# A change to a kernel

A Trainium2 kernel in Tile for eight cores. Each change is traced through the code before it is run; then its result is given, and at the end why.

## The inputs

From the reference program:

~~~python
D_MODEL = 1024
BATCH = 1
SEQ = 1024
DEPTH = 1
HEAD_DIM = 64
NA_HEADS = 8
NA_WIDTH = NA_HEADS * HEAD_DIM
NA_KH = 8
NA_KW = 16
GRID_W = 64
SWA_Q_HEADS = 8
SWA_KV_HEADS = 2
SWA_WIDTH = SWA_Q_HEADS * HEAD_DIM
SWA_KV_WIDTH = SWA_KV_HEADS * HEAD_DIM
SWA_WINDOW = 128
SWA_BLOCK = 128
ROPE_THETA = 10000.0
MIX_WIDTH = NA_WIDTH + SWA_WIDTH
LN_EPS = 1e-5
MASK_VALUE = -1e30
SECTION_WIDTHS = (NA_WIDTH, NA_WIDTH, NA_WIDTH, NA_WIDTH, SWA_WIDTH, SWA_KV_WIDTH, SWA_KV_WIDTH, SWA_WIDTH)
IN_WIDTH = sum(SECTION_WIDTHS)
SPLIT_POINTS = tuple(sum(SECTION_WIDTHS[:i + 1]) for i in range(len(SECTION_WIDTHS) - 1))
DEEPNORM_ALPHA = (2.0 * DEPTH) ** 0.25
DEEPNORM_BETA = (8.0 * DEPTH) ** -0.25
kernel_name = "hymba_natten_swa_deepnorm_encoder"
_drawn_inputs = setup_float32
def setup_float32(seed: int = 0) -> dict:
    key = jax.random.key(0)
    k_x, k_in, k_rpb, k_sink, k_out, k_g, k_b = jax.random.split(key, 7)
    x = jax.random.normal(k_x, (BATCH, SEQ, D_MODEL), jnp.float32)
    col_scale = jnp.concatenate([
        jnp.ones((2 * NA_WIDTH,), jnp.float32),
        jnp.full((NA_WIDTH,), DEEPNORM_BETA, jnp.float32),
        jnp.ones((NA_WIDTH + SWA_WIDTH + SWA_KV_WIDTH,), jnp.float32),
        jnp.full((SWA_KV_WIDTH,), DEEPNORM_BETA, jnp.float32),
        jnp.ones((SWA_WIDTH,), jnp.float32),
    ])
    w_in = jax.random.normal(k_in, (DEPTH, D_MODEL, IN_WIDTH), jnp.float32) * (D_MODEL ** -0.5) * col_scale
    rel_pos_bias = 0.02 * jax.random.normal(k_rpb, (DEPTH, NA_HEADS, 2 * NA_KH - 1, 2 * NA_KW - 1), jnp.float32)
    sink_logits = 0.5 * jax.random.normal(k_sink, (DEPTH, SWA_Q_HEADS), jnp.float32)
    w_out = jax.random.normal(k_out, (DEPTH, MIX_WIDTH, D_MODEL), jnp.float32) * (MIX_WIDTH ** -0.5) * DEEPNORM_BETA
    ln_gain = 1.0 + 0.02 * jax.random.normal(k_g, (DEPTH, D_MODEL), jnp.float32)
    ln_bias = 0.02 * jax.random.normal(k_b, (DEPTH, D_MODEL), jnp.float32)
    return {"x": x, "w_in": w_in, "rel_pos_bias": rel_pos_bias, "sink_logits": sink_logits,
            "w_out": w_out, "ln_gain": ln_gain, "ln_bias": ln_bias}
def setup_float32(seed=0):
    import zlib
    import numpy as np
    out = dict(_drawn_inputs(seed))
    spreads = {}
    factors = {'rel_pos_bias': 64.0, 'sink_logits': 64.0, 'ln_gain': 7.316, 'ln_bias': 7.415}
    for name, (base, spread) in spreads.items():
        noise = np.random.default_rng([zlib.crc32(name.encode()), seed]).standard_normal(out[name].shape)
        drawn = base * np.exp(spread * noise) if base else spread * noise
        out[name] = __import__('jax').numpy.asarray(drawn.astype(out[name].dtype))
    for name, factor in factors.items():
        out[name] = (out[name] * factor).astype(out[name].dtype)
    return out
def setup_inputs():
    return {k: jnp.asarray(v).astype(jnp.bfloat16) for k, v in setup_float32(0).items()}
~~~

## The kernel

This version passes the check below.

~~~python
import ml_dtypes
import numpy as np
from concourse import mybir, bass
from concourse.libnrt import ArmIdentity
from concourse.kernels.custom_comms.operand import get_peer_info
PA = {ArmIdentity(k, n=128).logical: ArmIdentity(k, n=128).pa for k in range(128)}
DT = mybir.dt.bfloat16
F32 = mybir.dt.float32
ACTF = mybir.ActivationFunctionType
OP = mybir.AluOpType
ALPHA = 2.0 ** 0.25
NEG = -1e30
KS = [0, 8, 24, 40]
KWID = [24, 32, 32, 24]
def input_shard_spec():
    return {
        "x": (None, ("core_a", "core_b", "hbm"), None),
        "rel_pos_bias": (None, ("core_a", "core_b", "hbm"), None, None),
        "sink_logits": (None, ("core_a", "core_b", "hbm")),
    }
def bf(a):
    return np.ascontiguousarray(np.asarray(a, np.float32)).astype(ml_dtypes.bfloat16)
def edge_masks():
    rm = np.full((128, 2, 12), NEG, np.float32)
    cms = []
    for p in range(128):
        for h in range(2):
            r0 = min(max(8 * h + p // 16 - 4, 0), 8)
            for kr in range(12):
                if r0 <= kr + 4 * h < r0 + 8:
                    rm[p, h, kr] = 0.0
    for b in (0, 1, 3):
        m = np.full((128, KWID[b]), NEG, np.float32)
        for p in range(128):
            c0 = min(max(16 * b + p % 16 - 8, 0), 48)
            for j in range(KWID[b]):
                if c0 <= KS[b] + j < c0 + 16:
                    m[p, j] = 0.0
        cms.append(m)
    return np.concatenate([rm.reshape(128, 24)] + cms, 1)
def swa_mask():
    q = np.arange(128)[:, None]
    j = np.arange(128)[None, :]
    prev = np.where(j >= q, 0.0, NEG)
    nxt = np.where(j <= q, 0.0, NEG)
    return np.concatenate([prev, np.zeros((128, 128)), nxt], 1)
def rope_tables():
    inv = 10000.0 ** (-np.arange(0, 64, 2) / 64.0)
    ang = inv[:, None] * np.arange(1024)[None, :]
    cos, sin = np.cos(ang), np.sin(ang)
    return np.concatenate([cos, cos], 0), np.concatenate([sin, sin], 0)
def rot_matrix():
    m = np.zeros((64, 64), np.float32)
    for d in range(32):
        m[d + 32, d] = -1.0
        m[d, d + 32] = 1.0
    return m
def consts():
    rot = rot_matrix()
    eye = np.eye(64, dtype=np.float32)
    cols = [np.concatenate([rot, rot], 0)]
    for mat in (eye, rot):
        for h in range(2):
            m = np.zeros((128, 128), np.float32)
            m[64 * h:64 * h + 64, 0:64] = mat
            m[64 * h:64 * h + 64, 64:128] = mat
            cols.append(m)
    cols.append(swa_mask())
    return np.concatenate(cols, 1)
def kernel(tc, ins, outs):
    nc = tc.nc
    x, w, wo = ins["x"], ins["w_in"], ins["w_out"]
    out = outs[0]
    cosv, sinv = rope_tables()
    cpack = consts()
    NCP = cpack.shape[1]
    c_em = nc.inline_tensor(bf(edge_masks()), name="c_em")
    c_pack = nc.inline_tensor(bf(cpack), name="c_pack")
    c_qtab = nc.inline_tensor(bf(np.concatenate([sinv, cosv], 0)), name="c_qtab")
    kt = np.zeros((128, 8, 256), np.float32)
    for r in range(8):
        kt[:, r, 0:128] = np.tile(cosv[:, r * 128:(r + 1) * 128], (2, 1))
        kt[:, r, 128:256] = np.tile(sinv[:, r * 128:(r + 1) * 128], (2, 1))
    c_ktab = nc.inline_tensor(bf(kt.reshape(128, 2048)), name="c_ktab")
    c_zero = nc.inline_tensor(bf(np.zeros((1, 264))), name="c_zero")
    kk, mm = np.arange(128)[:, None], np.arange(128)[None, :]
    comb = np.concatenate([(kk % 64 == mm % 64) / 1024.0, (kk % 32 == mm % 32) / 1024.0, np.full((128, 128), 1e-5 / 128)], 1)
    c_comb = nc.inline_tensor(comb.astype(np.float32), name="c_comb")
    scr = nc.dram_tensor("rpb_scr", [1, 768], DT)
    with tc.sbuf_pool(name="sb", bufs=1) as sb, tc.sbuf_pool(name="wk", bufs=4) as wk, \
            tc.psum_pool(name="pa", bufs=4) as pa_, tc.psum_pool(name="pb", bufs=2) as pb_, \
            tc.psum_pool(name="pc", bufs=2) as pc_, tc.manual_schedule():
        S = lambda shape, name, d=DT: sb.tile(shape, d, name=name)
        xn = [S([128, 512], f"xn{i}") for i in range(2)]
        em = S([128, 104], "em")
        cp = S([128, NCP], "cp")
        wt = [S([128, 8, 128], f"w{i}") for i in range(3)]
        wkv = S([128, 8, 256], "wkv")
        qtab = S([128, 1024], "qtab")
        ktab = S([128, 256], "ktab")
        combT = S([128, 384], "combT", F32)
        sink = S([128, 1], "sink")
        nsink = S([128, 1], "nsink", F32)
        rpbT = S([128, 512], "rpbT")
        wos = S([128, 8, 1024], "wos")
        PH = [(0, 2), (2, 1), (3, 1)]
        TK = [32 * n for _, n in PH]
        FC = [256 * n for _, n in PH]
        xres = [S([128, FC[i]], f"xres{i}") for i in range(3)]
        gbt = [S([128, 2, 512], "gb0"), S([128, 2, 256], "gb1")]
        mine = [S([128, 256], f"mine{p}") for p in range(4)]
        xTp = [S([128, 8, 256], f"xT{p}") for p in range(4)]
        kvs = S([128, 8, 192], "kvs")
        kvr = S([128, 8, 256], "kvr")
        mix = [S([128, 8, TK[i]], f"mix{i}") for i in range(3)]
        rcv = [S([128, 8, TK[i]], f"rcv{i}") for i in range(3)]
        zo = [S([128, FC[i]], f"zo{i}") for i in range(3)]
        gat = [S([128, 8, FC[i]], f"gat{i}") for i in range(3)]
        warm = S([128, 512], "warm")
        qT = S([128, 1024], "qT")
        qP = S([128, 1024], "qP")
        qS = S([128, 1024], "qS")
        kT = S([128, 1024], "kT")
        th = S([128, 1024], "th")
        G = S([128, 1024], "G")
        vE = S([128, 8, 128], "vE")
        vM = S([128, 8, 128], "vM")
        nsw = [S([128, 392], f"nsw{i}", F32) for i in range(4)]
        nc.sync.dma_start(out=xn[0][:], in_=x[0, :, 0:512])
        nc.sync.dma_start(out=xn[1][:], in_=x[0, :, 512:1024])
        pid = nc.sync.partition_id()
        pida = nc.scalar.partition_id()
        ident = S([128, 128], "ident")
        ones = S([128, 128], "ones")
        nc.gpsimd.memset(ones[:], 1.0)
        nc.gpsimd.affine_select(ident[:], ones[:], [[-1, 128]], OP.is_equal, 0.0, base=0, channel_multiplier=1)
        def wload(eng, pd, i, hf):
            c = [(0, 2048), (512, 1024), (1536, 2816)][i][hf]
            eng.dma_start(out=wt[i][:, :, hf * 64:(hf + 1) * 64],
                          in_=w[0, :, bass.ds(pd * 64 + c, 64)].rearrange("(k p) c -> p k c", p=128))
        for i in range(2):
            for hf in range(2):
                wload(nc.scalar, pida, i, hf)
        z_ap = scr[0:1, 0:1]
        nc.sync.dma_start(out=bass.AP(z_ap.tensor, z_ap.offset, [[597, 2], [1, 132]]),
                          in_=c_zero[0:1, 0:264].rearrange("o (a b) -> (o a) b", a=2))
        r_ap = ins["rel_pos_bias"][0, 0, 14:15, 0:1]
        with nc.allow_non_contiguous_dma(reason="small reversed table"):
            nc.sync.dma_start(out=scr[0, 132:597].rearrange("(a b) -> b a", b=31),
                              in_=bass.AP(r_ap.tensor, r_ap.offset, [[1, 31], [-31, 15]]))
        nc.sync.dma_start(out=em[:], in_=c_em[:])
        nc.sync.dma_start(out=sink[:], in_=ins["sink_logits"][0:1, 0:1].partition_broadcast(128))
        nc.sync.dma_start(out=wkv[:], in_=w[0, :, 2560:2816].rearrange("(k p) c -> p k c", p=128))
        s_ap = scr[0:1, 15:16]
        nc.sync.dma_start(out=rpbT[:, 0:497],
                          in_=bass.AP(s_ap.tensor, s_ap.offset, [[31, 8], [-1, 16], [1, 497]]))
        nc.sync.dma_start(out=ktab[:], in_=c_ktab[:, bass.ds(pid * 256, 256)])
        nc.sync.dma_start(out=cp[:], in_=c_pack[:])
        for hf in range(2):
            wload(nc.sync, pid, 2, hf)
        nc.sync.dma_start(out=qtab[:], in_=c_qtab[:])
        rotm = cp[64:128, 0:64]
        dup = [cp[:, 64 + 128 * i:192 + 128 * i] for i in range(4)]
        swm = cp[:, 576:960]
        RM = [em[:, 12 * h:12 + 12 * h] for h in range(2)]
        CM = {0: em[:, 24:48], 1: em[:, 48:80], 3: em[:, 80:104]}
        with tc.collective(replica_groups=[list(range(8))],
                           shared_outs=[t[:] for t in xTp] + [kvr[:, :, 64:256]] + [t[:] for t in rcv + gat], sems=11) as cc:
            sems = cc.sems
            nc.vector.memset(warm[:], 0.0)
            mhalf = S([128, 1], "mhalf", F32)
            def warmup(n):
                wps = pa_.tile([128, 512], F32, name="s")
                for _ in range(n):
                    nc.tensor.matmul(wps[:], warm[:, 0:128], warm[:], start=True, stop=True)
            warmup(4)
            for p2 in range(2):
                tp = pb_.tile([128, 1024], DT, name="tp")
                for k in range(4):
                    nc.tensor.transpose(tp[:, k * 128:(k + 1) * 128], xn[p2][:, k * 128:(k + 1) * 128], ident[:])
                for q in range(2):
                    nc.vector.tensor_copy(mine[2 * p2 + q][:], tp[:, q * 256:(q + 1) * 256])
            for p in range(4):
                inc = cc.remote_dma_broadcast_einops(xTp[p][:], mine[p][:], remote_sem=sems[p], repeat="R p f -> S p R f")
                if p == 0:
                    nc.gpsimd.memset(vE[:], 0.0)
                    nc.gpsimd.memset(vM[:], 0.0)
            nc.gpsimd.memset(qP[64:128, :], 0.0)
            nc.gpsimd.memset(mhalf[:], -0.5)
            nc.gpsimd.memset(kvr[:, :, 0:64], 0.0)
            for p in range(4):
                cc.wait_inc(sems[p], inc, acquire=[xTp[p][:]])
            warmup(8)
            def xTk(k, h):
                return xTp[k // 2][:, 4 * h:4 * h + 4, (k % 2) * 128:(k % 2) * 128 + 128]
            Bt = {}
            T1h = S([128, 2, 12, 32], "T1h")
            for h in range(2):
                st = (15 - (4 if h == 0 else 0)) * 31
                v = rpbT[:, st:st + 1]
                tv = bass.AP(v.tensor, v.offset, [v.ap[0], [-31, 12], [1, 32]])
                nc.vector.tensor_tensor(T1h[:, h], tv, RM[h].unsqueeze(2).broadcast_to([128, 12, 32]), OP.add)
            for h in range(2):
                for b in (0, 1, 3):
                    W = KWID[b]
                    j0 = 8 if b == 0 else 0
                    t = S([128, 12 * W], f"B{h}{b}")
                    nc.vector.tensor_tensor(t[:].rearrange("p (m j) -> p m j", j=W), T1h[:, h, :, j0:j0 + W],
                                            CM[b].unsqueeze(1).broadcast_to([128, 12, W]), OP.add)
                    Bt[(h, b)] = t
                Bt[(h, 2)] = Bt[(h, 1)]
            nc.vector.tensor_scalar(nsink[:], sink[:], -1.0, None, OP.mult)
            for i in range(4):
                nc.vector.tensor_copy(nsw[i][:, 384:385], nsink[:])
            kv_ = {}
            def kvproj():
                pkv = kv_["p"] = pb_.tile([128, 512], F32, name="tp")
                mk = lambda k: mine[k // 2][:, (k % 2) * 128:(k % 2) * 128 + 128]
                for k in range(8):
                    nc.tensor.matmul(pkv[:, 0:128], wkv[:, k, 0:128], mk(k), start=k == 0, stop=k == 7)
                for k in range(8):
                    nc.tensor.matmul(pkv[:, 128:256], mk(k), wkv[:, k, 128:256], start=k == 0, stop=k == 7)
                kb = kv_["kb"] = S([128, 128], "kb")
                nc.vector.tensor_copy(kb[:], pkv[:, 0:128])
                nc.scalar.copy(kvs[:, :, 0:64].rearrange("p (h g) c -> p h g c", g=4),
                               pkv[:, 128:256].rearrange("p (h c) -> p h c", h=2).unsqueeze(2).broadcast_to([128, 2, 4, 64]))
            def kvrope():
                kb = kv_["kb"]
                pr = pb_.tile([128, 512], F32, name="tp")
                for i in range(4):
                    nc.tensor.matmul(pr[:, i * 128:(i + 1) * 128], dup[i], kb[:], start=True, stop=True)
                k1 = S([128, 512], "k1")
                nc.vector.tensor_tensor(k1[:].rearrange("p (t h c) -> p t h c", t=2, h=2), pr[:].rearrange("p (t h c) -> p t h c", t=2, h=2),
                                        ktab[:].rearrange("p (t c) -> p t c", t=2).unsqueeze(2).broadcast_to([128, 2, 2, 128]), OP.mult)
                for h in range(2):
                    nc.vector.tensor_tensor(kvs[:, 4 * h:4 * h + 4, 64:192],
                                            k1[:, h * 128:(h + 1) * 128].unsqueeze(1).broadcast_to([128, 4, 128]),
                                            k1[:, 256 + h * 128:256 + (h + 1) * 128].unsqueeze(1).broadcast_to([128, 4, 128]), OP.add)
                inc = cc.remote_dma_broadcast_einops(kvr[:, :, 64:256], kvs[:], remote_sem=sems[10], rearrange="R p s f -> s p R f")
                cc.wait_inc(sems[10], inc, acquire=[kvr[:, :, 64:256]])
                loads()
            ps = [pa_.tile([128, 512], F32, name="s") for _ in range(3)] + [pc_.tile([128, 512], F32, name="o")]
            for p in range(4):
                for t in range(2):
                    for k in (2 * p, 2 * p + 1):
                        for h in range(2):
                            nc.tensor.matmul(ps[2 * t + h][:], wt[t][:, k, :], xTk(k, h), start=k == 0, stop=k == 7)
            H = [slice(0, 512), slice(512, 1024)]
            def qperm(hh):
                nc.vector.tensor_copy(qP[0:64, :].rearrange("p (b h r c) -> p h r b c", b=4, h=2, r=8)[:, hh],
                                      qT[0:64, H[hh]].rearrange("p (r b c) -> p r b c", b=4, r=8))
            def loads():
                nc.vector.tensor_copy(wos[0:1, 0, 0:1], kvs[0:1, 7, 64:65])
                for hf in range(2):
                    nc.sync.dma_start(out=wos[hf * 64:(hf + 1) * 64, :, :],
                                      in_=wo[0, hf * 512:(hf + 1) * 512, :].rearrange("(r p) f -> p r f", p=64))
                with nc.allow_non_contiguous_dma(reason="row groups"):
                    for i, (b0, nb) in enumerate(PH):
                        ng = 4 // nb
                        for cg in range(ng):
                            for rr in range(2):
                                p0 = cg * TK[i] + rr * 16 * nb
                                nc.sync.dma_start(out=xres[i][p0:p0 + 16 * nb, :],
                                                  in_=x[0, rr * 64 + 16 * b0:rr * 64 + 16 * b0 + 16 * nb, cg * FC[i]:(cg + 1) * FC[i]])
                    for t, ng in ((0, 2), (1, 4)):
                        f = 1024 // ng
                        for j, nm in enumerate(("ln_gain", "ln_bias")):
                            for cg in range(ng):
                                nc.sync.dma_start(out=gbt[t][cg * (128 // ng):(cg + 1) * (128 // ng), j, :],
                                                  in_=ins[nm][0:1, cg * f:(cg + 1) * f].partition_broadcast(128 // ng))
                nc.sync.dma_start(out=combT[:], in_=c_comb[:])
            vch = {}
            def vstrip(s):
                t = sb.tile([128, 16 * KWID[s]], DT, name=f"vS{s}")
                nc.gpsimd.tensor_copy(t[64:128, :].rearrange("p (r c) -> p r c", c=KWID[s]),
                                      kT[64:128, :].rearrange("p (r c) -> p r c", c=64)[:, :, KS[s]:KS[s] + KWID[s]])
                return t
            nc.scalar.activation(qT[:, H[0]], ps[0][:], ACTF.Copy, scale=0.125)
            nc.scalar.activation(qT[:, H[1]], ps[1][:], ACTF.Copy, scale=0.125)
            qperm(0)
            qperm(1)
            nc.vector.tensor_copy(kT[:, H[0]], ps[2][:])
            nc.scalar.copy(kT[:, H[1]], ps[3][:])
            kvproj()
            vst = {s: vstrip(s) for s in (0, 3, 1, 2)}
            def vtrans(pair):
                tp = pb_.tile([128, 1024], DT, name="tp")
                rows = 4 * KWID[pair[0]]
                dst = vE if rows == 96 else vM
                for si, s in enumerate(pair):
                    for rc in range(4):
                        o = si * 4 + rc
                        nc.tensor.transpose(tp[0:rows, o * 64:o * 64 + 64], vst[s][64:128, rc * rows:(rc + 1) * rows],
                                            ident[64:128, 64:128])
                        vch[(s, rc)] = dst[0:rows, o, :]
                nc.vector.tensor_copy(dst[0:rows, :, 0:64], tp[0:rows, 0:512].rearrange("p (o c) -> p o c", c=64))
            zp = {}
            def zproj(h, ks):
                def f():
                    if h not in zp:
                        zp[h] = pa_.tile([128, 512], F32, name="s")
                    pz = zp[h]
                    for k in ks:
                        nc.tensor.matmul(pz[:], wt[2][:, k, :], xTk(k, h), start=k == 0, stop=k == 7)
                return f
            def ztanh(h):
                nc.scalar.activation(th[:, H[h]], zp[h][:], ACTF.Tanh, scale=0.5)
            def zgate(h):
                nc.vector.scalar_tensor_tensor(G[:, H[h]], th[:, H[h]], 1.0, zp[h][:], OP.add, OP.mult)
            def qrope(h):
                rp = pa_.tile([128, 512], F32, name="s")
                nc.tensor.matmul(rp[0:64, :], rotm, qT[64:128, H[h]], start=True, stop=True)
                nc.vector.tensor_tensor(qS[0:64, H[h]], rp[0:64, :], qtab[0:64, H[h]], OP.mult)
            def qcos(h):
                nc.vector.tensor_tensor(qS[64:128, H[h]], qT[64:128, H[h]], qtab[64:128, H[h]], OP.mult)
            kg = kT[:].rearrange("p (r c) -> p r c", c=64)
            blocks = [("n", b, hh) for b in (0, 1, 2) for hh in range(2)] + [("w", n) for n in range(8)] \
                + [("n", 3, hh) for hh in range(2)]
            po = {}
            st_ = {}
            def get_po():
                if not po:
                    for hh in range(2):
                        po[hh] = pc_.tile([128, 512], F32, name="o")
                        nc.tensor.matmul(po[hh][:], warm[:, 0:128], warm[:], start=True, stop=False, skip_group_check=True)
                return po
            def do_S(i):
                bl = blocks[i]
                d = st_[i] = {}
                sp = pa_.tile([128, 512], F32, name="s")
                d["s"] = sp
                if bl[0] == "n":
                    _, b, hh = bl
                    n = 12 * KWID[b]
                    nc.tensor.matmul(sp[:, 0:n], qP[:, b * 256 + hh * 128:b * 256 + hh * 128 + 128],
                                     kg[:, 4 * hh:4 * hh + 12, KS[b]:KS[b] + KWID[b]], start=True, stop=True)
                    d["n"], d["bias"], d["chunks"] = n, Bt[(hh, b)][:], [(b, hh + c) for c in range(3)]
                    d["cw"] = 4 * KWID[b]
                else:
                    nb = bl[1]
                    lo, hi = max(nb - 1, 0), min(nb + 2, 8)
                    n = (hi - lo) * 128
                    nc.tensor.matmul(sp[:, 0:n], qS[:, nb * 128:(nb + 1) * 128], kvr[:, lo:hi, 128:256], start=True, stop=True)
                    m0 = 128 if nb == 0 else 0
                    d["n"], d["bias"], d["chunks"] = n, swm[:, m0:m0 + n], [("w", c) for c in range(lo, hi)]
                    d["cw"] = 128
            def do_ttr(i):
                d = st_[i]
                n = d["n"]
                mx = d["mx"] = wk.tile([128, 4], F32, name="mx")
                if blocks[i][0] == "w":
                    ns = nsw[i % 4]
                    lo, hi = 384 - n, 385
                    nc.vector.tensor_tensor_reduce(ns[:, lo:384], d["s"][:, 0:n], d["bias"], -1.0, nsink[:, 0:1], OP.add, OP.min, mx[:, 0:1])
                else:
                    ns = wk.tile([128, 384], F32, name="nsn")
                    lo, hi = 0, n
                    nc.vector.tensor_tensor_reduce(ns[:, 0:n], d["s"][:, 0:n], d["bias"], -1.0, 1e38, OP.add, OP.min, mx[:, 0:1])
                P = d["P"] = wk.tile([128, 400], DT, name="P")
                nc.scalar.activation(P[:, 0:hi - lo], ns[:, lo:hi], ACTF.Exp, bias=mx[:, 0:1], scale=-1.0, accum_out=mx[:, 1:2])
            def do_norm(i):
                d = st_[i]
                mx, P, n = d["mx"], d["P"], d["n"]
                nc.vector.reciprocal(mx[:, 2:3], mx[:, 1:2])
                nc.gpsimd.tensor_scalar(P[:, 0:n], P[:, 0:n], mx[:, 2:3], 0.5, OP.mult, OP.mult)
            def do_T(i):
                d = st_[i]
                P, cw, nch = d["P"], d["cw"], len(d["chunks"])
                pt = pb_.tile([128, 1024], DT, name="tp")
                for c in range(nch):
                    nc.tensor.transpose(pt[0:cw, c * 128:(c + 1) * 128], P[:, c * cw:(c + 1) * cw], ident[:])
                PT = d["PT"] = wk.tile([128, 384], DT, name="PT")
                eng = nc.vector.tensor_copy if i % 3 == 0 else nc.scalar.copy
                eng(PT[0:cw, 0:nch * 128], pt[0:cw, 0:nch * 128])
            first = {}
            def do_PV(i):
                d = st_[i]
                bl = blocks[i]
                cw, nch, PT = d["cw"], len(d["chunks"]), d["PT"]
                pos = get_po()
                if bl[0] == "n":
                    _, b, hh = bl
                    o = pos[hh][:].rearrange("p (r c) -> p r c", c=64)[:, :, 16 * b:16 * b + 16]
                    st0 = b < 2
                    lh = [vch[c] for c in d["chunks"]]
                else:
                    nb = bl[1]
                    pg = pos[nb // 4][:].rearrange("p (r c) -> p r c", c=64)
                    lh = [kvr[:, c[1], 0:128] for c in d["chunks"]]
                    r2 = 2 * (nb % 4)
                    for half in range(2):
                        o = pg[:, r2:r2 + 2, 32 * half:32 * half + 32]
                        for c in range(nch):
                            nc.tensor.matmul(o, lh[c], PT[0:cw, c * 128:(c + 1) * 128].rearrange("p (r c) -> p r c", c=64)[:, :, 32 * half:32 * half + 32],
                                             start=False, stop=False, skip_group_check=True)
                    return
                for c in range(nch):
                    nc.tensor.matmul(o, lh[c], PT[0:cw, c * 128:(c + 1) * 128], start=False, stop=False,
                                     skip_group_check=True)
            Gg = G[:].rearrange("p (r c) -> p r c", c=64)
            def gate(i):
                b0, nb = PH[i]
                for hh in range(2):
                    cs = slice(16 * b0, 16 * (b0 + nb))
                    pog = po[hh][:].rearrange("p (r c) -> p r c", c=64)
                    nc.vector.tensor_tensor(mix[i][:].rearrange("p s (rr c) -> p (s rr) c", rr=2)[:, 8 * hh:8 * hh + 8, :],
                                            pog[:, :, cs], Gg[:, 8 * hh:8 * hh + 8, cs], OP.mult)
                inc = cc.remote_dma_broadcast_einops(rcv[i][:], mix[i][:], remote_sem=sems[4 + i], rearrange="R p s f -> s p R f")
                cc.wait_inc(sems[4 + i], inc, acquire=[rcv[i][:]])
            pys = {}
            def op(i):
                py = pys[i] = pa_.tile([128, 512], F32, name="s")
                tk, fc = TK[i], FC[i]
                for R in range(8):
                    for cg in range(1024 // fc):
                        nc.tensor.matmul(py[cg * tk:(cg + 1) * tk, 0:fc], rcv[i][:, R, :], wos[:, R, cg * fc:(cg + 1) * fc],
                                         start=R == 0, stop=R == 7, skip_group_check=True, tile_position=(0, cg * tk))
            onec = S([128, 1], "onec", F32)
            nc.gpsimd.memset(onec[:], 1.0)
            def lnorm(i):
                py, fc = pys[i], FC[i]
                cm = combT[:, 0:128] if fc == 512 else combT[:, 128:256]
                gb = gbt[0] if fc == 512 else gbt[1]
                r = S([128, fc], f"r{i}", F32)
                sq = S([128, fc], f"sq{i}", F32)
                st = S([128, 8], f"st{i}", F32)
                nc.vector.scalar_tensor_tensor(r[:], xres[i][:], ALPHA, py[:, 0:fc], OP.mult, OP.add, accum_out=st[:, 0:1])
                nc.scalar.activation(sq[:], r[:], ACTF.Square, accum_out=st[:, 1:2])
                pst = pa_.tile([128, 512], F32, name="s")
                nc.tensor.matmul(pst[:, 0:2], cm, st[:, 0:2], start=True, stop=False, skip_group_check=True)
                nc.tensor.matmul(pst[:, 1:2], combT[:, 256:384], onec[:], start=False, stop=True, skip_group_check=True)
                nc.vector.tensor_copy(st[:, 2:4], pst[:, 0:2])
                nc.vector.scalar_tensor_tensor(st[:, 5:6], st[:, 2:3], st[:, 2:3], st[:, 3:4], OP.mult, OP.subtract, reverse1=True)
                nc.gpsimd.tensor_tensor(st[:, 6:7], st[:, 5:6], mhalf[:], OP.pow)
                nc.vector.scalar_tensor_tensor(r[:], r[:], st[:, 2:3], gb[:, 0, :], OP.subtract, OP.mult)
                nc.vector.scalar_tensor_tensor(zo[i][:], r[:], st[:, 6:7], gb[:, 1, :], OP.mult, OP.add)
            def gather(i):
                for arm in tc.SwitchCoreId([mybir.EngineType.Pool], n=128):
                    me = arm.logical % 8
                    base = arm.logical - me
                    pa = PA[base]
                    peer = get_peer_info(arm.pa, pa)
                    cc.remote_dma(gat[i][:, me, :], zo[i][:], remote_sem=sems[7 + i], pid=pa.pnc, routing_id=pa.rid,
                                  dma_engine_mask=peer.peer_dma_mask)
                    if me == 0:
                        cc.wait_inc(sems[7 + i], sum(bin(get_peer_info(PA[base + k], pa).peer_dma_mask).count("1") for k in range(8)),
                                    acquire=[gat[i][:]])
            def steps(lo, hi, extra):
                for t in range(lo, hi):
                    if t + 1 < len(blocks) and t + 1 not in st_:
                        do_S(t + 1)
                    if t < len(blocks):
                        do_ttr(t)
                    if 0 <= t - 1 < len(blocks):
                        do_norm(t - 1)
                    for f in extra.get((t, "a"), ()):
                        f()
                    if 0 <= t - 2 < len(blocks):
                        do_T(t - 2)
                    if 0 <= t - 3 < len(blocks):
                        do_PV(t - 3)
                    for f in extra.get((t, "b"), ()):
                        f()
            do_S(0)
            do_S(1)
            zproj(0, range(8))()
            steps(0, 19, {
                (0, "a"): [kvrope],
                (1, "a"): [lambda: vtrans((0, 3)), lambda: ztanh(0)],
                (2, "a"): [lambda: zgate(0), lambda: vtrans((1, 2)), lambda: qcos(0)],
                (3, "a"): [lambda: qrope(0)],
                (4, "a"): [lambda: qcos(1), zproj(1, range(0, 4))],
                (5, "a"): [lambda: qrope(1), zproj(1, range(4, 8))],
                (6, "a"): [lambda: ztanh(1)],
                (7, "a"): [lambda: zgate(1)],
                (16, "b"): [lambda: gate(0), lambda: gate(1)],
                (18, "b"): [lambda: gate(2)],
            })
            op(0)
            lnorm(0)
            gather(0)
            op(1)
            lnorm(1)
            op(2)
            gather(1)
            lnorm(2)
            gather(2)
        with tc.If(pid == 0):
            for i, (b0, nb) in enumerate(PH):
                tk, fc = TK[i], FC[i]
                for cg in range(1024 // fc):
                    for rr in range(2):
                        p0 = cg * tk + rr * 16 * nb
                        nc.sync.dma_start(
                            out=out[0].rearrange("(r rr c) f -> rr c r f", rr=2, c=64)[rr, 16 * b0:16 * (b0 + nb), :, cg * fc:(cg + 1) * fc],
                            in_=gat[i][p0:p0 + 16 * nb, :, :])
~~~

## The check

Each version is built for the chip and then run in the instruction-level simulator with its race detector on. The run must end, and the outputs must be finite and agree with the reference within bounds. A version can fail by a data race, a semaphore race, a deadlock, NaN or inf, wrong values, a read of memory that it has not written, or a refusal by the build. The simulator fills memory that was never written with NaN and refuses most reads of bytes that still belong to an earlier tile. Tile gives a tile its slot at its first write; tiles of one tag take their slots in the order in which the code first writes them, while other ready work may be reordered; a deadlock over slots is found when the kernel is built.

## Change 1, to the kernel above

~~~diff
--- before.py
+++ after.py
@@ -138,9 +138,10 @@
             c = [(0, 2048), (512, 1024), (1536, 2816)][i][hf]
             eng.dma_start(out=wt[i][:, :, hf * 64:(hf + 1) * 64],
                           in_=w[0, :, bass.ds(pd * 64 + c, 64)].rearrange("(k p) c -> p k c", p=128))
-        for i in range(2):
-            for hf in range(2):
-                wload(nc.scalar, pida, i, hf)
+        wload(nc.scalar, pida, 0, 0)
+        wload(nc.scalar, pida, 0, 1)
+        wload(nc.sync, pid, 1, 1)
+        wload(nc.scalar, pida, 1, 0)
         z_ap = scr[0:1, 0:1]
         nc.sync.dma_start(out=bass.AP(z_ap.tensor, z_ap.offset, [[597, 2], [1, 132]]),
                           in_=c_zero[0:1, 0:264].rearrange("o (a b) -> (o a) b", a=2))
@@ -182,9 +183,8 @@
                     nc.vector.tensor_copy(mine[2 * p2 + q][:], tp[:, q * 256:(q + 1) * 256])
             for p in range(4):
                 inc = cc.remote_dma_broadcast_einops(xTp[p][:], mine[p][:], remote_sem=sems[p], repeat="R p f -> S p R f")
-                if p == 0:
-                    nc.gpsimd.memset(vE[:], 0.0)
-                    nc.gpsimd.memset(vM[:], 0.0)
+            nc.gpsimd.memset(vE[:], 0.0)
+            nc.gpsimd.memset(vM[:], 0.0)
             nc.gpsimd.memset(qP[64:128, :], 0.0)
             nc.gpsimd.memset(mhalf[:], -0.5)
             nc.gpsimd.memset(kvr[:, :, 0:64], 0.0)
@@ -224,11 +224,13 @@
                 nc.vector.tensor_copy(kb[:], pkv[:, 0:128])
                 nc.scalar.copy(kvs[:, :, 0:64].rearrange("p (h g) c -> p h g c", g=4),
                                pkv[:, 128:256].rearrange("p (h c) -> p h c", h=2).unsqueeze(2).broadcast_to([128, 2, 4, 64]))
-            def kvrope():
+            def kvdup():
                 kb = kv_["kb"]
-                pr = pb_.tile([128, 512], F32, name="tp")
+                pr = kv_["pr"] = pb_.tile([128, 512], F32, name="tp")
                 for i in range(4):
                     nc.tensor.matmul(pr[:, i * 128:(i + 1) * 128], dup[i], kb[:], start=True, stop=True)
+            def kvrope():
+                pr = kv_["pr"]
                 k1 = S([128, 512], "k1")
                 nc.vector.tensor_tensor(k1[:].rearrange("p (t h c) -> p t h c", t=2, h=2), pr[:].rearrange("p (t h c) -> p t h c", t=2, h=2),
                                         ktab[:].rearrange("p (t c) -> p t c", t=2).unsqueeze(2).broadcast_to([128, 2, 2, 128]), OP.mult)
@@ -314,8 +316,8 @@
             def qcos(h):
                 nc.vector.tensor_tensor(qS[64:128, H[h]], qT[64:128, H[h]], qtab[64:128, H[h]], OP.mult)
             kg = kT[:].rearrange("p (r c) -> p r c", c=64)
-            blocks = [("n", b, hh) for b in (0, 1, 2) for hh in range(2)] + [("w", n) for n in range(8)] \
-                + [("n", 3, hh) for hh in range(2)]
+            blocks = [("n", b, hh) for b in (0, 1) for hh in range(2)] + [("w", n) for n in range(8)] \
+                + [("n", b, hh) for b in (2, 3) for hh in range(2)]
             po = {}
             st_ = {}
             def get_po():
@@ -370,7 +372,7 @@
                 for c in range(nch):
                     nc.tensor.transpose(pt[0:cw, c * 128:(c + 1) * 128], P[:, c * cw:(c + 1) * cw], ident[:])
                 PT = d["PT"] = wk.tile([128, 384], DT, name="PT")
-                eng = nc.vector.tensor_copy if i % 3 == 0 else nc.scalar.copy
+                eng = nc.vector.tensor_copy if i % 2 == 0 else nc.scalar.copy
                 eng(PT[0:cw, 0:nch * 128], pt[0:cw, 0:nch * 128])
             first = {}
             def do_PV(i):
@@ -417,15 +419,20 @@
                                          start=R == 0, stop=R == 7, skip_group_check=True, tile_position=(0, cg * tk))
             onec = S([128, 1], "onec", F32)
             nc.gpsimd.memset(onec[:], 1.0)
-            def lnorm(i):
+            lns = {}
+            def lnorm1(i):
                 py, fc = pys[i], FC[i]
-                cm = combT[:, 0:128] if fc == 512 else combT[:, 128:256]
-                gb = gbt[0] if fc == 512 else gbt[1]
                 r = S([128, fc], f"r{i}", F32)
                 sq = S([128, fc], f"sq{i}", F32)
                 st = S([128, 8], f"st{i}", F32)
+                lns[i] = (r, st)
                 nc.vector.scalar_tensor_tensor(r[:], xres[i][:], ALPHA, py[:, 0:fc], OP.mult, OP.add, accum_out=st[:, 0:1])
                 nc.scalar.activation(sq[:], r[:], ACTF.Square, accum_out=st[:, 1:2])
+            def lnorm2(i):
+                fc = FC[i]
+                r, st = lns[i]
+                cm = combT[:, 0:128] if fc == 512 else combT[:, 128:256]
+                gb = gbt[0] if fc == 512 else gbt[1]
                 pst = pa_.tile([128, 512], F32, name="s")
                 nc.tensor.matmul(pst[:, 0:2], cm, st[:, 0:2], start=True, stop=False, skip_group_check=True)
                 nc.tensor.matmul(pst[:, 1:2], combT[:, 256:384], onec[:], start=False, stop=True, skip_group_check=True)
@@ -463,27 +470,30 @@
                         f()
             do_S(0)
             do_S(1)
+            kvdup()
             zproj(0, range(8))()
             steps(0, 19, {
                 (0, "a"): [kvrope],
-                (1, "a"): [lambda: vtrans((0, 3)), lambda: ztanh(0)],
-                (2, "a"): [lambda: zgate(0), lambda: vtrans((1, 2)), lambda: qcos(0)],
-                (3, "a"): [lambda: qrope(0)],
+                (1, "a"): [lambda: qcos(0), lambda: qrope(0), lambda: vtrans((0, 3)), lambda: ztanh(0)],
+                (2, "a"): [lambda: zgate(0), lambda: vtrans((1, 2))],
                 (4, "a"): [lambda: qcos(1), zproj(1, range(0, 4))],
                 (5, "a"): [lambda: qrope(1), zproj(1, range(4, 8))],
                 (6, "a"): [lambda: ztanh(1)],
                 (7, "a"): [lambda: zgate(1)],
-                (16, "b"): [lambda: gate(0), lambda: gate(1)],
+                (14, "b"): [lambda: gate(0)],
+                (16, "b"): [lambda: gate(1), lambda: op(0)],
+                (17, "b"): [lambda: lnorm1(0)],
                 (18, "b"): [lambda: gate(2)],
             })
-            op(0)
-            lnorm(0)
+            op(1)
+            lnorm2(0)
             gather(0)
-            op(1)
-            lnorm(1)
+            lnorm1(1)
+            lnorm2(1)
+            gather(1)
             op(2)
-            gather(1)
-            lnorm(2)
+            lnorm1(2)
+            lnorm2(2)
             gather(2)
         with tc.If(pid == 0):
             for i, (b0, nb) in enumerate(PH):
~~~

### Trace

1. Hunks in order.
 (a) `wload` calls: the `wt[1]`, hf=1 half moves from the scalar queue to sync, using `pid`.
 (b) The `vE`/`vM` memsets move behind all four `xTp` broadcasts, on gpsimd.
 (c) `kvrope` splits into `kvdup` (PSUM tile `pr`, tag "tp") and `kvrope`, with `pr` passed through `kv_["pr"]`.
 (d) `blocks` is reordered: natten strips 0,1, then eight "w", then strips 2,3.
 (e) The `PT` copy engine is chosen by `i % 2`.
 (f) `lnorm` splits into `lnorm1`/`lnorm2`, with `r`, `st` kept in `lns`.
 (g) Schedule: `kvdup` before `zproj(0)`; `qcos(0)`/`qrope(0)` at t=1; `gate(0)` at 14b; `gate(1)` and `op(0)` at 16b; `lnorm1(0)` at 17b; the tail is reordered.

2. Hunk (a). The four calls still cover (0,0), (0,1), (1,1), (1,0). For (1,1) the offset is `pd * 64 + 1024`, columns 64:128 of `wt[1]`. `pid = nc.sync.partition_id()` stands above, so the register belongs to the issuing engine. The two halves are disjoint bytes, and the projection matmuls read `wt[t][:, k, :]` with Tile ordering both DMAs before them. Closed.

3. Hunk (b). Does a memset land after the v data? The data are written by `nc.vector.tensor_copy(dst[0:rows, :, 0:64], ...)` in `vtrans`, at t=1 and t=2, later in the code than the memsets, so Tile adds the write-after-write edge. Zeros in columns 64:128 still come first. `kvr[:, :, 0:64]` is unaffected. Closed.

4. Hunk (c), tag "tp", two slots. First writes: two input transposes, `pkv`, `pr`, vtrans(0,3), vtrans(1,2), T(0), and so on. `pr` needs the second input transpose's slot, freed by the copies into `mine`. vtrans(0,3) needs `pkv`, freed by the `kb` and `kvs` copies, which precede. vtrans(1,2) at t=2 needs `pr`, freed by the `k1` multiply at t=0. `kv_["kb"]` is set in `kvproj`, before `kvdup`; `kv_["pr"]` is set before `kvrope` at t=0. Nothing holds a slot across a later claim.

5. Tag "s", four slots, counted in rotation: two warmups s0,s1; ps0 s2, ps1 s3, ps2 s0; S(0) s1, S(1) s2, zp0 s3, S(2) s0 (t=1), rp0 s1 (t=1), S(3) s2 (t=2), S(4) s3 (t=3), S(5) s0 and zp1 s1 (t=4), S(6) s2 and rp1 s3 (t=5), S(7) s0 (t=6), S(8) s1 (t=7).
 rp0 needs S(0) released: `do_ttr(0)` at t=0. S(3) needs S(1): ttr(1) at t=1. S(4) needs zp0: `zgate(0)` at t=2. rp1 needs S(4): ttr(4) at t=4.
 S(8) needs zp1, whose last reader `zgate(1)` comes later in t=7. Is that a cycle? The vector work ahead of that reader is ttr(7) and the reciprocal of block 6, which need S(7) and Exp(6); `ztanh(1)` was issued at t=6. None needs S(8), so the PE only waits. With free-pool allocation, S(6)'s or rp1's slot would be free anyway. Closed.

6. Hunk (d): are the "w" operands ready in their earlier place? Indices: 0–3 strips 0,1; 4–11 w0–w7; 12,13 strip 2; 14,15 strip 3. w0 is issued by `do_S(4)` at t=3. It reads `qS[:, 0:128]`: rows 64:128 by `qcos(0)` and rows 0:64 by `qrope(0)`, both at t=1. Left in the former place (t=2, t=3 "a"), the rope would follow that read; the move covers it. w3 (index 7) ends at column 512, still the first half. w4 is index 8, `do_S(8)` at t=7; `qcos(1)` at t=4 and `qrope(1)` at t=5 precede. `kvr` is acquired at t=0.
 PV: strip 0 needs `vE` (t=1) at t=3; strip 1 needs `vM` (t=2) at t=5. Closed.

7. Work tiles. `nsw[i % 4]` for i=4..11 repeats every four; ttr(8) on `nsw[0]` follows Exp(4), and the sink column 384 is never overwritten since the write ends at 384. `P` lives t to t+2, `PT` t+2 to t+3, `mx` t to t+1, each with four slots. Hunk (e) only picks between two engines that both read PSUM and write SBUF. Closed.

8. Gates. `gate(0)` reads po columns 0:32: strips 0,1 and the w half 0. The last contributor is index 11, PV at t=14; extras "b" run after `do_PV(t - 3)`, so 14b is just late enough. `gate(1)` reads 32:48: strip 2 (12,13) plus w half 1; PV(13) is at t=16, then 16b. `gate(2)`: PV(15) at t=18, 18b. `G` is complete after zgate(1) at t=7.
 Does `gate(0)` race PV(12) at t=15 in the same bank? DVE read and PE write share a bank, a collision by the Trainium skill's PSUM page if simultaneous, but both go through the `po` tile, where Tile serializes same-bank engine pairs. The accumulation bits stay set from the `start=True` zero matmul, and block order does not change the sums beyond rounding.

9. Collective waits. The engine executing `cc.wait_inc` is not printed; take the worst case, Pool. Then after 14b Pool waits for eight `gate(0)` sends before norm(14) and norm(15). Each core's send depends on its own PV(11), the earlier `xTp` and `kvr` exchanges, and nothing after 14b of any peer. Likewise `gate(1)` depends on PV(13), which needs norm(13) at t=14, already ahead of 14b. No cross-core cycle. Each of `sems[4..6]` has one exchange and one wait.

10. `op(0)` at 16b reads `rcv[0]` (acquired in `gate(0)`) and `wos` (from `loads()` at t=0). The PE may stall there before T(15) and PV(14), PV(15). `gate(0)` and `gate(1)` are ahead of it on every core, so the stall ends. py0 takes an "s" slot after S(15), issued at t=14; ttr(12) at t=12 had freed one. PT(14) is copied by the vector engine at t=16, before `gate(1)`. Closed.

11. Hunk (f) and the tail. `lnorm1(0)` at 17b reads py0 and `xres[0]`, writes `r0`, `sq0`, `st0[:, 0:2]`. `lnorm2(0)` reads `r0` and `st0[:, 0:2]` through `lns[0]`, then writes columns 2:4, 5 and 6 before reading them. `fc`, `cm`, `gb` are recomputed. "s" order py0, py1, pst0, pst1, py2, pst2: py2 would reuse py0's slot, pst2 py1's, both read by then.
 py1 stays live across `gather(0)`; its Pool wait on core 0 needs peers' `zo[0]`, which need only the broadcasts sent by 18b. `gather(1)` before `op(2)` holds no PE input, since `rcv[2]` is acquired at 18b. Each `sems[7 + i]` keeps one use.

12. Weighing: no fault found. The riskiest new access is the early `gate(0)` read of `po` columns 0:32, closed by `(14, "b")` following `do_PV(11)`; next is w0's read of `qS`, closed by `qrope(0)` at t=1. The remaining doubt is the unseen builder behaviour of the earlier waits. The forecast is a pass.

Verdict before the run: it passes the check (chance of passing: 88 in 100).

### Result

The version passed the check.

## Why change 1 passed

A near version read memory that it had not written, or went out of bounds:

~~~text
concourse.bass_interp.WorkerFailure: Worker process crashed during simulation: 2 (exit code 1), 3 (exit code 1), 6 (exit code 1), 7 (exit code 1), 8 (exit code 1)
Worker 2 raised RuntimeError: Attempt to read data for sbuf tensor qS_156 (id: 51) accessed memory that's partially uninitialized
(The other workers' errors are in this exception's `raised`, and on stderr.)
~~~

From that version to this one:

~~~diff
--- before.py
+++ after.py
@@ -475,7 +475,6 @@
             steps(0, 19, {
                 (0, "a"): [kvrope],
-                (1, "a"): [lambda: vtrans((0, 3)), lambda: ztanh(0)],
-                (2, "a"): [lambda: zgate(0), lambda: vtrans((1, 2)), lambda: qcos(0)],
-                (3, "a"): [lambda: qrope(0)],
+                (1, "a"): [lambda: qcos(0), lambda: qrope(0), lambda: vtrans((0, 3)), lambda: ztanh(0)],
+                (2, "a"): [lambda: zgate(0), lambda: vtrans((1, 2))],
                 (4, "a"): [lambda: qcos(1), zproj(1, range(0, 4))],
                 (5, "a"): [lambda: qrope(1), zproj(1, range(4, 8))],
~~~

The place most easily broken is the query rope of the first half. With "w" blocks at indices 4 to 11, w0 is index 4, so `do_S(4)` at t=3 reads `qS[:, nb * 128:(nb + 1) * 128]`, columns 0:128, over all 128 partitions. In `steps`, `do_S(t + 1)` stands before the extras of the same t. The passing version runs `qcos(0)` (rows 64:128) and `qrope(0)` (rows 0:64) at t=1, so both halves have a recorded writer before the read.

The near version kept `qrope(0)` in `(3, "a")`, behind `do_S(4)` of that step. Tile draws a dependency only on an access already traced, so the w0 matmul had no write of rows 0:64 to wait for. Its message, "sbuf tensor qS_156 ... partially uninitialized", fits: rows 64:128 had been written by `qcos(0)` at t=2, rows 0:64 had not. The message names no rows and no instruction, but w0's matmul is the only read of `qS` traced before `qrope(0)`, and these are the only lines that differ. In the kernel before the change w0 was index 6, issued at t=5, which protected the old slots.

The other early read holds by one position: `gate(0)` at `(14, "b")` comes after `do_PV(11)`, the last write into `po` columns 0:32. The rule is the code's trace order together with the message.

The trace in hindsight. The forecast was right. Step 6 decided it: it placed `do_S(4)` at t=3, both writers at t=1, and named the former slots as the failure; the near run confirms that, though of the two only `qrope(0)` at t=3 follows the read, while `qcos(0)` at t=2 precedes it. One false step. Step 11: "its Pool wait on core 0" is untrue, since `cc.wait_inc` by default executes nothing and holds no engine; core 0's later accesses to `gat[i]` wait. Step 9 took a Pool wait as a guessed worst case, which that fact makes unnecessary. The slot rotations of steps 4, 5, 10 and 11 recount correctly. The pass settles the doubt in step 12 about builder behaviour for this schedule in the simulator; a chip run is not run.

To carry over. When a block list is reordered under a step schedule, recompute the step at which each block's first matmul is issued and check that every partition half of its operand is written in an earlier step, since extras of the same step come after `do_S`.
